# A change to a kernel

A Trainium2 kernel in raw Bass. Each change is traced through the code before it is run; then its result is given, and at the end why.

## The inputs

From the reference program:

~~~python
D_MODEL = 1024
BATCH = 1
SEQ = 1024
DEPTH = 1
CHUNK = 64
Q_BLOCK = 128
HEAD_DIM = D_MODEL // 16
NEG_INF = -1e30
H_A = 4
H_IDX = 4
D_IDX = HEAD_DIM // 2
TOPK_MAX = 256
H_B = 4
CONV_K = 4
H_C = 4
N_PREV_CHUNKS = 8
MAX_REL_PAST = 128
N_REL = CHUNK + MAX_REL_PAST
H_D = 4
DQ_D = HEAD_DIM // 2
W_A = H_A * HEAD_DIM
W_B = H_B * HEAD_DIM
W_C = H_C * HEAD_DIM
W_D = H_D * 2 * DQ_D
W_BRANCH = W_A
N_BRANCH = 4
COL_SIZES = (W_A, W_A, W_A, H_IDX * D_IDX, D_IDX, H_IDX,
             W_B, W_B, W_B, H_B, H_B, W_B,
             W_C, W_C, W_C,
             W_D, W_D, W_D)
C_IN = sum(COL_SIZES)
N_GROUPS = 4
EXPERTS_PER_GROUP = 8
N_EXPERTS = N_GROUPS * EXPERTS_PER_GROUP
TOP_K_INNER = 2
F_EXPERT = D_MODEL // 2
MOE_BLOCK = 128
kernel_name = 'hybrid_gated_dsa_mlstm_band_diffattn_hmoe'
_drawn_inputs = setup_inputs
def setup_inputs(seed: int = 0) -> dict:
    key = jax.random.key(seed)
    ks = jax.random.split(key, 24)
    f32 = jnp.float32
    nl = DEPTH
    def nrm(k, shape, scale):
        return jax.random.normal(k, shape, f32) * scale
    return {
        'x': nrm(ks[0], (BATCH, SEQ, D_MODEL), 1.0),
        'norm_mix_g': 1.0 + nrm(ks[1], (nl, D_MODEL), 0.01),
        'w_in': nrm(ks[2], (nl, D_MODEL, C_IN), D_MODEL ** -0.5),
        'conv_w': nrm(ks[3], (nl, CONV_K, 2 * W_B), CONV_K ** -0.5),
        'conv_b': nrm(ks[4], (nl, 2 * W_B), 0.01),
        'mlstm_i_bias': nrm(ks[5], (nl, H_B), 0.1),
        'mlstm_f_bias': jnp.linspace(3.0, 6.0, H_B, dtype=f32)[None, :] + nrm(ks[6], (nl, H_B), 0.1),
        'mlstm_norm_g': 1.0 + nrm(ks[7], (nl, W_B), 0.01),
        'relpos_bias': nrm(ks[8], (nl, H_C, N_REL), 0.1),
        'diff_lambda': nrm(ks[9], (nl, 4, DQ_D), 0.1),
        'diff_norm_g': 1.0 + nrm(ks[10], (nl, W_D), 0.01),
        'w_branch': nrm(ks[11], (nl, N_BRANCH, W_BRANCH, D_MODEL), W_BRANCH ** -0.5),
        'w_gate': nrm(ks[12], (nl, D_MODEL, N_BRANCH * D_MODEL), D_MODEL ** -0.5),
        'w_out': nrm(ks[13], (nl, D_MODEL, D_MODEL), (N_BRANCH * D_MODEL) ** -0.5),
        'norm_ffn_g': 1.0 + nrm(ks[14], (nl, D_MODEL), 0.01),
        'router_group_w': nrm(ks[15], (nl, D_MODEL, N_GROUPS), D_MODEL ** -0.5),
        'router_group_b': nrm(ks[16], (nl, N_GROUPS), 0.01),
        'router_expert_w': nrm(ks[17], (nl, D_MODEL, N_EXPERTS), D_MODEL ** -0.5),
        'router_expert_b': nrm(ks[18], (nl, N_EXPERTS), 0.01),
        'expert_w1': nrm(ks[19], (nl, N_EXPERTS, D_MODEL, F_EXPERT), D_MODEL ** -0.5),
        'expert_w3': nrm(ks[20], (nl, N_EXPERTS, D_MODEL, F_EXPERT), D_MODEL ** -0.5),
        'expert_w2': nrm(ks[21], (nl, N_EXPERTS, F_EXPERT, D_MODEL), F_EXPERT ** -0.5),
        'final_norm_g': 1.0 + nrm(ks[22], (D_MODEL,), 0.01),
    }
def setup_inputs(seed=0):
    import zlib
    import numpy as np
    out = dict(_drawn_inputs(seed))
    spreads = {}
    factors = {'norm_mix_g': 2.824,
     'conv_b': 27.349,
     'mlstm_i_bias': 64.0,
     'mlstm_norm_g': 45.869,
     'relpos_bias': 8.0,
     'diff_lambda': 4.0,
     'diff_norm_g': 27.688,
     'router_group_b': 31.801,
     'router_expert_b': 11.526,
     'final_norm_g': 31.862,
     'norm_ffn_g': 5.579}
    for name, (base, spread) in spreads.items():
        noise = np.random.default_rng([zlib.crc32(name.encode()), seed]).standard_normal(out[name].shape)
        drawn = base * np.exp(spread * noise) if base else spread * noise
        out[name] = jnp.asarray(drawn.astype(out[name].dtype))
    for name, factor in factors.items():
        out[name] = (out[name] * factor).astype(out[name].dtype)
    return out
~~~

## The kernel

This version passes the check below. Parts that the changes do not touch are left out, as marked.

~~~python
# ... lines 1 to 4 stand in the diff
F32R = mybir.dt.float32r
I32 = mybir.dt.int32
U32 = mybir.dt.uint32
ALU = mybir.AluOpType
ACT = mybir.ActivationFunctionType
AX = mybir.AxisListType
P = 128
SEQ = 1024
DM = 1024
NT = SEQ // P
KC = DM // P
CH = 64
HD = 64
NH = 4
W = NH * HD
DI = 32
# ... lines 21 to 23 left out
TAKEN = -3e38
# ... lines 25 to 27 left out
NG, EG, NE = 4, 8, 32
FE = 512
# ... lines 30 to 35 stand in the diff
NTT = 18
# ... lines 37 to 51 left out
    sem, count = chain
    def link(ins):
        count[0] += 1
        ins.then_inc(sem, 1)
        eng.wait_ge(sem, count[0])
    return link
def build(nc, a):
    ctx = ExitStack()
    with ctx:
        first = 16512
        ctx.enter_context(nc.sbuf_tensor("sbuf_room", [P, 207 * 256], F32))
        def sb(name, shape, at_kb, dt=F32):
            return nc.alloc_sbuf_tensor_at(name, shape, dt, offset=first + int(at_kb * KB))
        early = []
        def sem(name):
            return nc.alloc_semaphore(name=name)
# ... lines 68 to 70 left out
        def dram(name, shape, dt=F32):
            return nc.dram_tensor(name, shape, dt, kind="Internal").ap()
        s = Shared()
        s.sb, s.sem, s.dram = sb, sem, dram
        s.dve_chain, s.act_chain, s.pool_chain = ((sem(n), [0]) for n in ("dve_chain", "act_chain", "pool_chain"))
        s.psum = ctx.enter_context(nc.psum_tensor("psum", [P, 8, 512], F32))
        s.ident = sb("ident", [P, P], 204)
# ... lines 78 to 91 left out
        s.w_hi = [sb(f"w_hi_{i}", [P, KC, P], 179.25 + 4 * i, F32R) for i in range(2)]
# ... lines 93 to 113 left out
        def select(link, count):
            for b, k in half_steps[taken[0]:taken[0] + count]:
# ... lines 116 to 120 left out
                if k == 2 * TOPK // 8 - 1:
# ... lines 122 to 128 stand in the diff
        s.yT_back = dram("yT_back", [2, P, 2, SEQ])
        s.gate_pre = dram("gate_pre", [NGT, P, SEQ])
# ... lines 131 to 136 left out
        s.wb_hi = [sb(f"wb_hi{i}", [P, 4, 2, P], (200, 172)[i], F32R) for i in range(2)]
# ... lines 138 to 144 stand in the diff
            nc.release_semaphore(handle)
# ... lines 146 to 148 left out
        s.x2 = [sb(f"x2_{t}", [P, DM], 32 + 4 * t) for t in range(NT)]
        s.gates = sb("gates", [P, 2, NT], 202)
        s.row_of = sb("row_of", [P, 2 * NT], 202.125, I32)
# ... lines 152 to 158 stand in the diff
        s.ov_f = sb("ov_f", [1, 2, N_OV], 202.5)
        s.ov_i = sb("ov_i", [1, 2, N_OV], 202.75, I32)
        s.wa = [[sb(f"wa{j}_{q}", [P, 2, 2, FE], (96, 0)[j] + 8 * q) for q in range(4)] for j in range(2)]
        s.wd = [[sb(f"wd{j}_{q}", [P, 2, DM], 128 + 16 * j + 8 * q) for q in range(2)] for j in range(2)]
        s.wa_in = [[sem(f"wa_in{j}_{q}") for q in range(4)] for j in range(2)]
# ... lines 164 to 170 stand in the diff
        def load_a(eng, e, j, q, done=None):
            eng.dma_start(s.wa[j][q][:, :, :, :], a["expert_up"][bass.ds(e, 1), q].rearrange("o p c m n -> (o p) c m n")
                          ).then_inc(s.wa_in[j][q] if done is None else done, 16)
        def load_b(eng, e, j, q, done=None):
            eng.dma_start(s.wd[j][q][:, :, :], a["expert_down"][bass.ds(e, 1), q].rearrange("o p f n -> (o p) f n")
                          ).then_inc(s.wb_in[j][q] if done is None else done, 16)
        s.load_a, s.load_b = load_a, load_b
        s.sem = fresh_sem
        mix(nc, a, s)
        routing = route(nc, a, s)
        s.sem = late_sem
# ... lines 182 to 210 left out
    sb, sem, psum = s.sb, s.sem, s.psum
# ... lines 212 to 221 left out
    rows = [sb(f"rows{i}", [NH, SEQ], 64 + 4 * i) for i in range(4)]
    gain = sb("gain1", [P, DM], 187.25)
# ... lines 224 to 252 left out
    ident_ready, const_ready = sem("ident_ready"), sem("const_ready")
# ... lines 254 to 256 left out
    xT_ready, h_high, h_low = sem("xT_ready"), sem("h_high"), sem("h_low")
    tok_ready, tok_taken = sem("tok_ready"), sem("tok_taken")
# ... lines 259 to 280 left out
        first = i - i % 2
# ... lines 282 to 720 left out
            def turn(t):
                pe.wait_ge(normed, t + 1)
                for q in range(2):
                    n = 2 * t + q
                    if n >= 4:
                        pe.wait_ge(h_low, n - 3)
                    for c in range(4):
                        ins = nc.tensor.transpose(psum[:, n % 4, c * P:(c + 1) * P],
                                                  xs[:, t, (4 * q + c) * P:(4 * q + c + 1) * P], s.ident[:, :])
                    ins.then_inc(xT_ready, 1)
# ... lines 731 to 886 left out
    sb, sem, psum = s.sb, s.sem, s.psum
# ... lines 888 to 892 left out
    zeros = sb("zeros", [CAP, DM], 191.25)
# ... lines 894 to 922 left out
    scaled, inv_ready = sem("scaled"), sem("inv_ready")
# ... lines 924 to 1332 left out
            def turn(i):
                what, g0, ng, last = groups[i]
                for j in range(ng):
                    ins = nc.tensor.transpose(psum[:, 4 + i % 2, j * P:(j + 1) * P],
                                              pbuf[bufs(what)[0]][:, (g0 + j) * P:(g0 + j + 1) * P], s.ident[:, :])
                ins.then_inc(pt_ready, 1)
# ... lines 1339 to 1399 left out
    sb, sem, psum = s.sb, s.sem, s.psum
# ... lines 1401 to 1568 left out
def route(nc, a, s):
    sb, sem, psum = s.sb, s.sem, s.psum
    gain = sb("gain2", [P, DM], 160)
    h2 = [sb(f"h2_{i}", [P, DM], 164 + 4 * i) for i in range(2)]
    xT = [sb(f"x2T{i}", [P, KC, P], 192 + 4 * i) for i in range(2)]
    gain_col = sb("gain_col", [P, KC], 201.6875)
    rw = sb("rw", [P, KC, NG + NE], 200)
# ... lines 1576 to 1603 stand in the diff
    hot_ready, hot_used = sem("hot_ready"), sem("hot_used")
# ... lines 1605 to 1615 stand in the diff
                s.load_a(sp, 0, 0, 3)
# ... lines 1617 to 1636 stand in the diff
                           pattern=[[1, P]], channel_multiplier=-1).then_inc(const_ready, 1)
# ... lines 1638 to 1660 stand in the diff
            act.wait_ge(summed, t + 1)
            nc.scalar.activation(rms[:, t:t + 1], ssq[:, t:t + 1], ACT.Sqrt, bias=eps[:, 0:1],
                                 scale=1.0 / DM).then_inc(rooted, 1)
        def turned(t):
            for h in range(2):
                act.wait_ge(xT_ready, 2 * t + h + 1)
                if t >= 2 and h == 0:
# ... lines 1668 to 1673 stand in the diff
        turned(0)
        for t in range(2, NT):
# ... lines 1676 to 1692 stand in the diff
            dve.wait_ge(out_ready, 2 * t + h + 1)
# ... lines 1694 to 1697 left out
        def square(t):
            x2 = s.x2[t][:, :]
            dve.wait_ge(x2_ready, 2 * t + 2)
            if t >= 2:
                dve.wait_ge(h2_stored[t % 2], 16 * (t // 2))
            nc.vector.tensor_tensor_reduce(out=h2[t % 2][:, :], in0=x2, in1=x2, scale=1.0, scalar=0.0,
                                           op0=ALU.mult, op1=ALU.add, accum_out=ssq[:, t:t + 1]
# ... lines 1705 to 1721 stand in the diff
            if t:
                link(nc.vector.tensor_tensor(cum[:, t, :], cum[:, t - 1, :], both[:, t - 1, :], ALU.add))
# ... lines 1724 to 1761 stand in the diff
            for k in range(2):
                ins = nc.vector.tensor_tensor(picked[:, k, t0:t1, :], hot[:, k, t0:t1, :], pos, ALU.mult)
            link(ins)
            link(nc.vector.tensor_reduce(out=asg[:, 0, :, t0:t1], in_=picked[:, :, t0:t1, :], axis=AX.X,
                                         op=ALU.add))
            for k in range(2):
                ins = nc.vector.tensor_tensor(hot_c[:, k, t0:t1, :],
                                              iota_c[:, :].unsqueeze(1).to_broadcast([P, t1 - t0, CAP]),
                                              asg[:, 0, k, t0:t1].unsqueeze(2).to_broadcast([P, t1 - t0, CAP]),
                                              ALU.is_equal)
            ins.then_inc(hot_ready, 1)
# ... lines 1773 to 1789 left out
        for t in range(2):
            inverse(t)
# ... lines 1792 to 1797 stand in the diff
            inverse(t)
            if t < NT - 1:
                rows(t)
# ... lines 1801 to 1813 stand in the diff
# ... lines 1814 to 1816 left out
# ... lines 1817 to 1827 stand in the diff
            nc.tensor.matmul(at, triu[:, :], both[:, t0:t1, :].rearrange("p t e -> p (t e)"), start=True, stop=False)
            nc.tensor.matmul(at, ones[:, :], cum[:, t0:t1, :].rearrange("p t e -> p (t e)"), start=False,
                             stop=True).then_inc(pos_ready, 1)
# ... lines 1831 to 1837 left out
        def turn(t, h):
            pe.wait_ge(x2_ready, 2 * t + h + 1)
            if t:
                pe.wait_ge(xT_taken, 2 * t + h - 1)
            for c in range(4):
                k = 4 * h + c
                ins = nc.tensor.transpose(psum[:, 4 + h, c * P:(c + 1) * P],
                                          s.x2[t][:, k * P:(k + 1) * P], s.ident[:, :])
            ins.then_inc(xT_ready, 1)
        def logits(t, h):
            pe.wait_ge(xT_taken, 2 * t + h + 1)
            if h == 0 and t:
                pe.wait_ge(lg_taken, t)
            if h == 0 and t == 0:
                pe.wait_ge(rw_scaled, 1)
            for k in range(4 * h, 4 * h + 4):
                ins = nc.tensor.matmul(psum[:, 6, 0:NG + NE], xT[t % 2][:, k, :],
                                       rw[:, k, :], start=(k == 0), stop=(k == KC - 1))
            if h == 1:
                ins.then_inc(logits_ready, 1)
# ... lines 1858 to 1863 stand in the diff
        for t in range(2, NT):
            last = t - 1 if t > 2 else 0
            if t == NT - 1:
                pe.wait_ge(settled, 1)
# ... lines 1868 to 1874 left out
# ... lines 1875 to 1880 stand in the diff
                for h in range(2):
                    turn(1, h)
# ... lines 1883 to 1901 stand in the diff
        tokens(EARLY, NT).then_inc(hot_used, 1)
    return Engines(sync=sync, gpsimd=gpsimd, scalar=scalar, vector=vector, tensor=tensor)
def experts(nc, a, s):
    sb, sem, psum = s.sb, s.sem, s.psum
    wa, wb = s.wa, s.wd
    wa_lo, w_hi, xg, xg_in = s.wa_lo, s.w_ring, s.xg, s.xg_in
    wb_lo = [[sb(f"wb_lo{j}_{q}", [P, 2, DM], 128 + 16 * j + 8 * q, F32R) for q in range(2)] for j in range(2)]
    xT_hi = [sb(f"xT_hi{i}", [P, KC, CAP], 72 + 3 * i, F32R) for i in range(2)]
    xT_lo = [sb(f"xT_lo{i}", [P, KC, CAP], 80 + 3 * i, F32R) for i in range(2)]
# ... lines 1911 to 1916 left out
    late, asg = s.late, s.asg
# ... lines 1918 to 1925 left out
    table = sb("act_table", [P, 1], 203.875)
# ... lines 1927 to 1933 stand in the diff
    y_stored, y_half = s.y_stored, sem("y_half")
    ov = {n: sem("ov_" + n) for n in ("go", "idx", "rows", "weights", "xT", "xT_taken", "up", "glu", "half",
                                      "hid", "hT", "hT_taken", "y", "y_taken", "stored")}
    UP, Y = 4, 6
    def up_bank(i, j):
        return Y if isinstance(i, int) and (i, j) == (0, 0) else UP
# ... lines 1940 to 1949 stand in the diff
        for c in range(KC):
            ins = nc.tensor.transpose(psum[:, c // 4, (c % 4) * CAP:(c % 4 + 1) * CAP],
                                      xg[j][:, c * P:(c + 1) * P], s.ident[0:CAP, 0:CAP])
        return ins
# ... lines 1954 to 1958 left out
    def x_banks():
        return psum[:, 0:2, 0:4 * CAP]
    def x_flat(x):
        return x[:, :, :].rearrange("p (b c) n -> p b (c n)", b=2)
# ... lines 1963 to 1966 left out
    def hi_end(q):
        return wa_lo[0][q][:, :, :, :].rearrange("p c m n -> p (c m n)").rearrange("p (f n) -> p f n", f=2)
# ... lines 1969 to 1974 stand in the diff
# ... lines 1975 to 1979 left out
    def overflow(eng, body, before=None):
# ... lines 1981 to 1989 left out
    def sync(sp):
        def refill(i, j, up, down):
            if up:
                for q in range(4):
                    sp.wait_ge(a_used, i * 8 + (4 * j - 8 + q + 1))
                    s.load_a(sp, i * 2 + j, j, q)
            if down:
# ... lines 1997 to 2003 stand in the diff
                refill(i, j, True, True)
# ... lines 2005 to 2016 left out
    def gpsimd(pool):
        def rows(j, done):
            pool.indirect_dma_start(xg[j][:, :], None, s.h2_rows,
                                    bass.IndirectOffsetOnAxis(ap=idx[j][:, 0:1].bitcast(U32), axis=0)
                                    ).then_inc(done, 16)
# ... lines 2022 to 2035 left out
        def body(b):
# ... lines 2037 to 2041 left out
            pool.sem_inc(ov["go"], 1)
# ... lines 2043 to 2045 left out
# ... lines 2046 to 2052 stand in the diff
                    for m in range(2):
# ... lines 2054 to 2056 left out
            ins.then_inc(a_used, 1)
        def down(i, j, first, halves=range(2), end=False):
# ... lines 2059 to 2072 left out
            for q in halves:
# ... lines 2074 to 2078 left out
                w_h = hi_b(j, q)
                for c in range(2):
                    f = 2 * q + c
                    for r, (x, w) in enumerate(((t_hi, w_h), (t_hi, wb_lo[j][q]), (t_lo, w_h))):
                        for h in range(2):
                            ins = nc.tensor.matmul(psum[0:CAP, Y + h, :], x[:, f, :],
                                                   w[:, c, h * 512:(h + 1) * 512],
# ... lines 2086 to 2094 stand in the diff
                pe.wait_ge(hid_ready, 1)
                h_transposes().then_inc(hT_ready, 1)
            up(i, j, 1)
            if not last:
                pe.wait_ge(xg_in[1 - j], i * 16 + (16 + 16 * j))
                x_transposes(1 - j).then_inc(xT_ready, 1)
# ... lines 2101 to 2119 left out
        def body(b):
# ... lines 2121 to 2136 left out
                                           start=(f == 0), stop=(f == FT - 1))
# ... lines 2138 to 2149 stand in the diff
            act.wait_ge(s.wb_in[j][q], i * 16 + 16)
            sem_, value = used
# ... lines 2152 to 2168 left out
        def y_out(i, j, first):
# ... lines 2170 to 2172 left out
            nc.scalar.activation(yo[j][:, :], y_banks().rearrange("p a b -> p (a b)"),
                                 ACT.Copy).then_inc(y_taken, 1)
            act.wait_ge(y_taken, i * 2 + (j + 1))
            act.dma_start(s.ys[bass.ds((i * 2 + j) * CAP, CAP), :], yo[j][:, :]).then_inc(y_stored[j], 16)
        def body(i, j, start, last):
# ... lines 2178 to 2191 stand in the diff
                act.wait_ge(hid_ready, i * 2 + j)
            nc.scalar.activation(act_[:, :], psum[0:CAP, up_bank(i, j), :], ACT.Sigmoid).then_inc(glu_ready, 1)
# ... lines 2194 to 2219 left out
        def body(b):
# ... lines 2221 to 2225 left out
            nc.scalar.activation(h_flat(hT_ov), h_bank(), ACT.Copy).then_inc(ov["hT_taken"], 1)
            act.wait_ge(ov["y"], b + 1)
            nc.scalar.activation(yo[0][:, :], y_banks().rearrange("p a b -> p (a b)"),
                                 ACT.Copy).then_inc(ov["y_taken"], 1)
            act.wait_ge(ov["y_taken"], b + 1)
# ... lines 2231 to 2246 stand in the diff
            high = hi_end(q) if end else hi_b(j, q)
            nc.vector.tensor_tensor(wb_lo[j][q][:, :, :].rearrange("p f n -> p (f n)"),
# ... lines 2249 to 2258 stand in the diff
        def blocks_of_experts():
            dve.wait_ge(s.late_ready, 1)
# ... lines 2261 to 2277 left out
            link(nc.vector.tensor_tensor(hot2[:, :, :], late["e"][:, :].unsqueeze(1).to_broadcast(every),
                                         line(1).unsqueeze(2).to_broadcast(every), ALU.is_equal))
# ... lines 2280 to 2294 stand in the diff
# ... lines 2295 to 2303 left out
# ... lines 2304 to 2309 stand in the diff
# ... lines 2310 to 2318 left out
        link(nc.vector.tensor_reduce(out=line(2), in_=picked2[:, :, :], axis=AX.X, op=ALU.add))
        link(nc.vector.scalar_tensor_tensor(out=line(5), in0=line(3), scalar=float(NE - 1), in1=line(2),
                                            op0=ALU.add, op1=ALU.add))
# ... lines 2322 to 2324 left out
        link(nc.vector.scalar_tensor_tensor(out=line(7), in0=line(5), scalar=float(CAP), in1=line(4),
                                            op0=ALU.mult, op1=ALU.add))
# ... lines 2327 to 2330 left out
        link(nc.vector.tensor_reduce(out=s.ov_f[:, 0, :], in_=cmpj[:, :, :], axis=AX.X, op=ALU.add))
# ... lines 2332 to 2356 left out
    sb, sem = s.sb, s.sem
# ... lines 2358 to 2361 left out
    ssq, rms, eps = sb("ssq6", [P, NT], 203.75), sb("rms6", [P, NT], 203.78125), sb("eps6", [P, 1], 203.8125)
# ... lines 2363 to 2396 left out
        link = chained(dve, s.dve_chain)
# ... lines 2398 to 2420 left out
    col, at = {}, 0
    for n, z in sizes.items():
        col[n] = w[:, :, at:at + z]
# ... lines 2424 to 2466 left out
~~~

## The check

Each version is built for the chip and then run in the instruction-level simulator with its race detector on. The run must end, and the outputs must be finite and agree with the reference within bounds. A version can fail by a data race, a semaphore race, a deadlock, NaN or inf, wrong values, a read of memory that it has not written, or a refusal by the build. The simulator fills memory that was never written with NaN and refuses most reads of bytes that still belong to an earlier tile.

## Change 1, to the kernel above

~~~diff
--- before.py
+++ after.py
@@ -1,4 +1,5 @@
 from contextlib import ExitStack
+from functools import partial
 import concourse.bass as bass
 from concourse import mybir
 F32 = mybir.dt.float32
@@ -30,6 +31,8 @@
 FT = FE // P
 CAP = 96
 N_OV = (2 * SEQ - NE) // CAP
+EARLY = 6
+ZERO_ROW = EARLY * P
 SLOTS = (NE + N_OV) * CAP
 KB = 1024
 T_QI, T_KI, T_QB, T_KB, T_QC, T_KC, T_QA, T_KA, T_QD, T_KD = 0, 1, 2, 4, 6, 8, 10, 12, 14, 16
@@ -122,7 +125,7 @@
                     link(nc.vector.tensor_scalar(sc, sc, 0.5 * TAKEN, NEG, ALU.is_gt, ALU.mult))
                 taken[0] += 1
         s.select, s.taken = select, taken
-        s.h2_rows = dram("h2_rows", [SEQ, DM])
+        s.h2_rows = dram("h2_rows", [SEQ + 1, DM])
         s.shifted = dram("shifted", [P, NH, 768])
         s.negm_rows = dram("negm_rows", [NT, NH, P])
         s.spill = dram("spill", [2, P, 6 * SEQ])
@@ -138,7 +141,7 @@
         s.sem = early_sem
         project(nc, a, s)
         attend(nc, a, s)
-        s.sem = late_sem = sem
+        s.sem = late_sem = s.spare = sem
         fresh = [sem(f"fresh{i}") for i in range(48)]
         nc.clear_and_free_semaphores(early)
         for handle in fresh:
@@ -152,7 +155,7 @@
         s.tok_of = sb("tok_of", [CAP, NE + N_OV], 202.25, I32)
         s.totals = sb("totals", [P, NE], 203)
         s.asg = sb("asg", [P, 8, 2, NT], 203.125)
-        s.late_ready, s.gather_out = sem("late_ready"), sem("gather_out")
+        s.late_ready, s.routed = sem("late_ready"), sem("routed")
         s.late = {n: sb("late_" + n, shape, at) for n, shape, at in (
             ("e", [P, NE], 196), ("steps", [P, (SEQ - 1) // CAP], 196.125), ("b", [P, NE + N_OV + 1], 196.25),
             ("c", [P, CAP], 196.5), ("tok", [P, NT], 196.875))}
@@ -164,7 +167,8 @@
         s.wa_lo = [[sb(f"wa_lo{j}_{q}", [P, 2, 2, FE], (96, 0)[j] + 8 * q, F32R) for q in range(4)] for j in range(2)]
         s.w_ring = [sb(f"w_hi{i}", [P, 2048], 160 + 8 * i, F32R) for i in range(4)]
         s.xg = [sb(f"xg{i}", [CAP, DM], 64 + 4 * i) for i in range(2)]
-        s.a_high, s.a_low = sem("a_high"), sem("a_low")
+        s.a_high, s.a_low, s.a_used = sem("a_high"), sem("a_low"), sem("a_used")
+        s.w0_hi = [sb(f"w0_hi{q}", [P, 2048], 128 + 8 * q, F32R) for q in range(4)]
         s.xg_in = [sem(f"xg_in{i}") for i in range(2)]
         s.tok_ready = sem("slot_tokens")
         s.wb_in = [[sem(f"wb_in{j}_{q}") for q in range(2)] for j in range(2)]
@@ -1576,28 +1580,36 @@
     rb = sb("rb", [P, NG + NE], 201.25)
     ssq, rms = sb("ssq2", [P, NT], 201.5), sb("rms2", [P, NT], 201.5625)
     eps = sb("eps4", [P, 1], 201.625)
-    EARLY = 6
     hot_m, hot_c = sb("hot_m", [P, 2, NT, NE], 204.75, F32R), sb("hot_c", [P, 2, NT, CAP], 184, F32R)
     triu, ones = sb("triu", [P, P], 172), sb("ones", [P, P], 172.5)
     iota_e = sb("iota_e", [P, NE], 173)
-    iota_r = sb("iota_r", [P, NE], 173.125)
     iota_c = sb("iota_c", [P, CAP], 173.25)
     tok_id = sb("tok_id", [P, NT], 174)
     asg = s.asg
     v = sb("r_v", [P, 24, NT], 175.25)
-    lg = sb("lg", [P, NT, NG + NE], 176)
-    e1, t1, t2 = (sb(f"r_{n}", [P, NE], 177.25 + 0.125 * k) for k, n in enumerate(["e1", "t1", "t2"]))
+    PAD = 8 - NG
+    lg = sb("lg", [P, NT, PAD + NG + NE], 176)
+    e1 = sb("r_e1", [P, NE], 177.25)
+    top_g, top_e = sb("r_top_g", [P, 8], 177.375), sb("r_top_e", [P, 8], 177.40625)
+    at_g, at_e = sb("r_at_g", [P, 8], 177.4375, U32), sb("r_at_e", [P, 8], 177.46875, U32)
     g_d, g_e = sb("g_d", [P, NT, NG], 177.625), sb("g_e", [P, NT, NG], 177.75)
     og = sb("r_og", [P, NG], 177.875)
     hot = sb("r_hot", [P, 2, NT, NE], 178)
     both, cum = sb("r_both", [P, NT, NE], 180), sb("r_cum", [P, NT, NE], 181)
     tot = sb("r_tot", [P, NE], 182)
     picked = sb("r_picked", [P, 2, NT, NE], 190)
+    tok_z, iota_1 = sb("tok_z", [P, NT], 174.0625), sb("iota_1", [P, CAP], 174.125)
+    oh_late = [sb(f"oh_late{i}", [P, CAP], 174.5 + 0.375 * i) for i in range(2)]
+    oh_early, near = sb("oh_early", [P, EARLY, CAP], 120), sb("near", [P, NT], 182.25)
+    zeros = sb("zero_row", [P, DM // P], 177.9375)
+    blank = sb("blank", [P, 4 * CAP], 122.25, F32R)
+    tok0, xg0 = sb("tok0", [CAP, 1], 203.625, I32), sb("xg_early", [CAP, DM], 152)
     rw_in, gain_in = sem("rw_in"), sem("gain_in")
     out_ready, x2_ready, summed, rooted = sem("out_ready"), sem("x2_ready"), sem("summed4"), sem("rooted")
     h2_ready, h2_stored, xT_ready, xT_taken = sem("h2_ready"), [sem(f"h2_stored{i}") for i in range(2)], \
         sem("x2T_ready"), sem("x2T_taken")
     rw_scaled = sem("rw_scaled")
+    s.h2_stored = h2_stored
     logits_ready = sem("logits_ready")
     const_ready = sem("const_ready4")
     soft_in, soft_out, assigned, counted = sem("soft_in"), sem("soft_out"), sem("assigned"), sem("counted")
@@ -1605,11 +1617,18 @@
     totalled = sem("totalled")
     settled, pos_ready = sem("settled"), sem("pos_ready")
     lg_taken = sem("lg_taken")
+    inversed, oh_ready, tok0_summed, tok0_ready = (s.spare(n) for n in ("inversed", "oh_ready", "tok0_summed", "tok0_ready"))
+    scaled = s.spare("row_scaled")
+    blank_set = s.spare("blank_set")
+    zero_set, zero_stored = s.spare("zero_set"), s.spare("zero_stored")
     def sync(sp):
         sp.dma_start(gain[:, :], a["g_ffn"].partition_broadcast(P)).then_inc(gain_in, 16)
         sp.dma_start(rw[:, :, :], a["w_router"]).then_inc(rw_in, 16)
         sp.dma_start(rb[:, :], a["b_router"].partition_broadcast(P)).then_inc(rw_in, 16)
         sp.dma_start(gain_col[:, :], a["g_ffn_col"]).then_inc(rw_in, 16)
+        sp.wait_ge(zero_set, 1)
+        sp.dma_start(s.h2_rows[ZERO_ROW:ZERO_ROW + 1, :].rearrange("o (p n) -> (o p) n", p=P), zeros[:, :]
+                     ).then_inc(zero_stored, 16)
         for t in range(NT):
             if t == NT - 1:
                 sp.wait_ge(out_ready, 2 * NT)
@@ -1617,20 +1636,23 @@
                 for q in range(2):
                     s.load_a(sp, 1, 1, q)
             sp.wait_ge(h2_ready, t + 1)
-            sp.dma_start(s.h2_rows[t * P:(t + 1) * P, :], h2[t % 2][:, :]).then_inc(h2_stored[t % 2], 16)
+            row = t * P + (t >= EARLY)
+            sp.dma_start(s.h2_rows[row:row + P, :], h2[t % 2][:, :]).then_inc(h2_stored[t % 2], 16)
             if t in (1, 3, 5):
                 sp.wait_ge(out_ready, 2 * t + 2)
                 s.load_a(sp, 0, 0, t // 2)
-                if t < 5:
-                    s.load_b(sp, 0, 0, t // 2)
-                else:
-                    s.load_b(sp, 1, 1, 0)
-        sp.wait_ge(s.xg_in[0], 16)
         for q in range(2, 4):
             s.load_a(sp, 1, 1, q)
-        s.load_b(sp, 1, 1, 1)
+        for q in range(4):
+            sp.wait_ge(s.a_used, q + 1)
+            if q < 2:
+                s.load_b(sp, 0, 0, q)
+            s.load_a(sp, 2, 0, q)
+        for q in range(2):
+            s.load_b(sp, 1, 1, q)
     def gpsimd(pool):
         link = chained(pool, s.pool_chain)
+        pool.memset(zeros[:, :], 0.0).then_inc(zero_set, 1)
         pool.memset(eps[:, :], EPS).then_inc(const_ready, 1)
         link(pool.memset(triu[:, :], 1.0))
         pool.affine_select(out=triu[:, :], in_=triu[:, :], compare_op=ALU.is_gt, fill=0.0, base=0,
@@ -1638,23 +1660,39 @@
         pool.memset(ones[:, :], 1.0).then_inc(const_ready, 1)
         exact = dict(allow_small_or_imprecise_dtypes=True)
         pool.iota(iota_e[:, :], pattern=[[1, NE]], base=0, channel_multiplier=0, **exact)
-        pool.iota(iota_r[:, :], pattern=[[-1, NE]], base=NE, channel_multiplier=0, **exact)
+        pool.iota(tok_z[:, :], pattern=[[P, NT]], base=-ZERO_ROW, channel_multiplier=1, **exact)
+        pool.iota(iota_1[:, :], pattern=[[1, CAP]], base=1, channel_multiplier=0, **exact)
+        pool.memset(lg[:, :, 0:PAD], TAKEN)
         pool.iota(iota_c[:, :], pattern=[[1, CAP]], base=0, channel_multiplier=0, **exact)
-        pool.iota(tok_id[:, :], pattern=[[P, NT]], base=0, channel_multiplier=1, **exact).then_inc(const_ready, 1)
+        pool.iota(tok_id[:, 0:EARLY], pattern=[[P, EARLY]], base=0, channel_multiplier=1, **exact)
+        pool.iota(tok_id[:, EARLY:NT], pattern=[[P, NT - EARLY]], base=ZERO_ROW + 1, channel_multiplier=1, **exact
+                  ).then_inc(const_ready, 1)
+        pool.wait_ge(out_ready, 2 * EARLY + 2)
+        pool.memset(blank[:, :].bitcast(F32), 0.0).then_inc(blank_set, 1)
+        pool.wait_ge(tok0_ready, 1)
+        pool.wait_ge(zero_stored, 16)
+        for k in range(2):
+            pool.wait_ge(h2_stored[k], 16 * EARLY // 2)
+        pool.indirect_dma_start(xg0[:, :], None, s.h2_rows[0:ZERO_ROW + 1, :],
+                                bass.IndirectOffsetOnAxis(ap=tok0[:, 0:1].bitcast(U32), axis=0)
+                                ).then_inc(s.xg_in[0], 16)
+        pool.wait_ge(scaled, 1)
+        last = h2[(NT - 1) % 2][:, :]
+        pool.tensor_tensor(last, last, gain[:, :], ALU.mult).then_inc(h2_ready, 1)
         pool.wait_ge(s.tok_ready, 1)
-        for j in range(2):
-            pool.indirect_dma_start(s.xg[j][:, :], None, s.h2_rows,
-                                    bass.IndirectOffsetOnAxis(ap=s.tok_of[:, j:j + 1].bitcast(U32), axis=0)
-                                    ).then_inc(s.xg_in[j], 16)
-            if j == 0:
-                pool.sem_inc(s.gather_out, 1)
+        for k in range(2):
+            pool.wait_ge(h2_stored[k], 16 * NT // 2)
+        pool.indirect_dma_start(s.xg[1][:, :], None, s.h2_rows,
+                                bass.IndirectOffsetOnAxis(ap=s.tok_of[:, 1:2].bitcast(U32), axis=0)
+                                ).then_inc(s.xg_in[1], 16)
         pool.wait_ge(logits_ready, NT)
         late = s.late
         pool.iota(late["e"][:, :], pattern=[[1, NE]], base=0, channel_multiplier=0, **exact)
         pool.iota(late["steps"][:, :], pattern=[[CAP, (SEQ - 1) // CAP]], base=CAP, channel_multiplier=0, **exact)
         pool.iota(late["b"][:, :], pattern=[[1, NE + N_OV + 1]], base=0, channel_multiplier=0, **exact)
         pool.iota(late["c"][:, :], pattern=[[1, CAP]], base=0, channel_multiplier=0, **exact)
-        pool.iota(late["tok"][:, :], pattern=[[P, NT]], base=0, channel_multiplier=1, **exact
+        pool.iota(late["tok"][:, 0:EARLY], pattern=[[P, EARLY]], base=0, channel_multiplier=1, **exact)
+        pool.iota(late["tok"][:, EARLY:NT], pattern=[[P, NT - EARLY]], base=ZERO_ROW + 1, channel_multiplier=1, **exact
                   ).then_inc(s.late_ready, 1)
     def scalar(act):
         def root(t):
@@ -1668,6 +1706,10 @@
                     act.wait_ge(logits_ready, t - 1)
                 nc.scalar.activation(xT[t % 2][:, 4 * h:4 * h + 4, :].rearrange("p c n -> p (c n)"),
                                      psum[:, 4 + h, :], ACT.Copy).then_inc(xT_taken, 1)
+        def high0(q):
+            act.wait_ge(s.wa_in[0][q], 16)
+            nc.scalar.activation(s.w0_hi[q][:, :], s.wa[0][q][:, :, :, :].rearrange("p c m n -> p (c m n)"),
+                                 ACT.Copy).then_inc(s.a_high, 1)
         act.wait_ge(const_ready, 4)
         root(0)
         root(1)
@@ -1676,17 +1718,17 @@
             turned(t - 1)
             if t < NT - 1:
                 root(t)
+            if 3 <= t < 6:
+                high0(t - 3)
         turned(NT - 1)
         root(NT - 1)
+        act.wait_ge(inversed, 1)
+        nc.scalar.activation(h2[(NT - 1) % 2][:, :], s.x2[NT - 1][:, :], ACT.Copy, scale=rms[:, NT - 1:NT]
+                             ).then_inc(scaled, 1)
         act.wait_ge(soft_in, 1)
         nc.scalar.activation(g_e[:, :, :], g_d[:, :, :], ACT.Exp).then_inc(soft_out, 1)
         act.wait_ge(soft_in, 2)
         nc.scalar.activation(v[:, 6, :], v[:, 5, :], ACT.Exp).then_inc(soft_out, 1)
-        act.wait_ge(h2_ready, NT)
-        act.wait_ge(h2_stored[0], 16 * NT // 2)
-        act.wait_ge(s.wa_in[0][0], 16)
-        nc.scalar.activation(s.w_ring[0][:, :], s.wa[0][0][:, :, :, :].rearrange("p c m n -> p (c m n)"),
-                             ACT.Copy).then_inc(s.a_high, 1)
     def vector(dve):
         link = chained(dve, s.dve_chain)
         def add(t, h):
@@ -1705,17 +1747,22 @@
                                            ).then_inc(summed, 1)
         def inverse(t):
             dve.wait_ge(rooted, t + 1)
-            link(nc.vector.reciprocal(rms[:, t:t + 1], rms[:, t:t + 1]))
+            ins = nc.vector.reciprocal(rms[:, t:t + 1], rms[:, t:t + 1])
+            if t == NT - 1:
+                ins.then_inc(inversed, 1)
+                dve.wait_ge(inversed, 1)
+            else:
+                link(ins)
         def rows(t):
             if t == 0:
                 dve.wait_ge(gain_in, 16)
             nc.vector.scalar_tensor_tensor(out=h2[t % 2][:, :], in0=s.x2[t][:, :], scalar=rms[:, t:t + 1],
                                            in1=gain[:, :], op0=ALU.mult, op1=ALU.mult).then_inc(h2_ready, 1)
-        def first(x, n, top, m):
-            link(nc.vector.tensor_reduce(out=top, in_=x, axis=AX.X, op=ALU.max))
-            link(nc.vector.scalar_tensor_tensor(out=t2[:, 0:n], in0=x, scalar=top, in1=iota_r[:, 0:n],
-                                                op0=ALU.is_equal, op1=ALU.mult))
-            link(nc.vector.tensor_reduce(out=m, in_=t2[:, 0:n], axis=AX.X, op=ALU.max))
+        def low0(q):
+            dve.wait_ge(s.a_high, q + 1)
+            w = s.wa[0][q][:, :, :, :].rearrange("p c m n -> p (c m n)")
+            nc.vector.tensor_tensor(s.wa_lo[0][q][:, :, :, :].rearrange("p c m n -> p (c m n)"), w,
+                                    s.w0_hi[q][:, :].bitcast(F32), ALU.subtract).then_inc(s.a_low, 1)
         def choose(t):
             def col(k):
                 return v[:, k, t:t + 1]
@@ -1724,38 +1771,54 @@
             else:
                 link(nc.vector.memset(cum[:, 0, :], 0.0))
             dve.wait_ge(logits_ready, t + 1)
-            nc.vector.scalar_tensor_tensor(out=lg[:, t, :], in0=psum[:, 6, 0:NG + NE], scalar=rms[:, t:t + 1],
+            nc.vector.scalar_tensor_tensor(out=lg[:, t, PAD:], in0=psum[:, 6, 0:NG + NE], scalar=rms[:, t:t + 1],
                                            in1=rb[:, :], op0=ALU.mult, op1=ALU.add).then_inc(lg_taken, 1)
             dve.wait_ge(lg_taken, t + 1)
-            lgg, lge = lg[:, t, 0:NG], lg[:, t, NG:NG + NE]
-            first(lgg, NG, col(0), col(1))
-            link(nc.vector.tensor_scalar(og[:, :], t2[:, 0:NG], col(1), -1e30, ALU.not_equal, ALU.mult))
+            lgg, lge = lg[:, t, PAD:8], lg[:, t, 8:]
+            link(nc.vector.max(top_g[:, :], lg[:, t, 0:8]))
+            link(nc.vector.max_index(at_g[:, :], top_g[:, :], lg[:, t, 0:8]))
+            link(nc.vector.tensor_scalar(og[:, :], iota_e[:, PAD:8], at_g[:, 0:1], -1e30, ALU.not_equal, ALU.mult))
             link(nc.vector.tensor_tensor(e1[:, :].rearrange("p (g e) -> p g e", g=NG),
                                          lge.rearrange("p (g e) -> p g e", g=NG),
                                          og[:, :].unsqueeze(2).to_broadcast([P, NG, EG]), ALU.add))
-            first(e1[:, :], NE, col(3), col(1))
-            link(nc.vector.tensor_scalar(hot[:, 0, t, :], t2[:, :], col(1), None, ALU.is_equal))
-            link(nc.vector.scalar_tensor_tensor(out=e1[:, :], in0=hot[:, 0, t, :], scalar=-2e30, in1=e1[:, :],
-                                                op0=ALU.mult, op1=ALU.add))
-            first(e1[:, :], NE, col(4), col(1))
-            ins = nc.vector.scalar_tensor_tensor(out=both[:, t, :], in0=t2[:, :], scalar=col(1),
+            link(nc.vector.max(top_e[:, :], e1[:, :]))
+            link(nc.vector.max_index(at_e[:, :], top_e[:, :], e1[:, :]))
+            link(nc.vector.tensor_scalar(hot[:, 0, t, :], iota_e[:, :], at_e[:, 0:1], None, ALU.is_equal))
+            ins = nc.vector.scalar_tensor_tensor(out=both[:, t, :], in0=iota_e[:, :], scalar=at_e[:, 1:2],
                                                  in1=hot[:, 0, t, :], op0=ALU.is_equal, op1=ALU.add)
-            if t == EARLY - 1:
+            if t in (EARLY - 1, EARLY):
                 ins.then_inc(settled, 1)
             elif t == NT - 1:
                 ins.then_inc(assigned, 1)
             else:
                 link(ins)
-            link(nc.vector.tensor_scalar(hot[:, 1, t, :], t2[:, :], col(1), None, ALU.is_equal))
-            if t == EARLY - 1:
-                dve.wait_ge(settled, 1)
+            link(nc.vector.tensor_scalar(hot[:, 1, t, :], iota_e[:, :], at_e[:, 1:2], None, ALU.is_equal))
+            if t in (EARLY - 1, EARLY):
+                dve.wait_ge(settled, t - EARLY + 2)
             nc.vector.tensor_scalar(hot_m[:, :, t, :], hot[:, :, t, :], tok_id[:, t:t + 1], None, ALU.mult)
-            ins = nc.vector.tensor_tensor(g_d[:, t, :], lgg, col(0).to_broadcast([P, NG]), ALU.subtract)
+            if t == NT - 1:
+                near_slots(3, t)
+            ins = nc.vector.tensor_tensor(g_d[:, t, :], lgg, top_g[:, 0:1].to_broadcast([P, NG]), ALU.subtract)
             if t == NT - 1:
                 ins.then_inc(soft_in, 1)
-            ins = nc.vector.tensor_tensor(col(5), col(4), col(3), ALU.subtract)
+            ins = nc.vector.tensor_tensor(col(5), top_e[:, 1:2], top_e[:, 0:1], ALU.subtract)
             if t == NT - 1:
                 ins.then_inc(soft_in, 1)
+        def first_slots(n, t0, t1):
+            dve.wait_ge(pos_ready, n)
+            link(nc.vector.scalar_tensor_tensor(
+                out=near[:, t0:t1], in0=psum[:, 7, t0 * NE:t1 * NE].rearrange("p (t e) -> p t e", e=NE)[:, :, 0],
+                scalar=1.0, in1=both[:, t0:t1, 0], op0=ALU.add, op1=ALU.mult))
+        def early_slots():
+            first_slots(1, 0, EARLY)
+            nc.vector.tensor_tensor(oh_early[:, :, :],
+                                    iota_1[:, :].unsqueeze(1).to_broadcast([P, EARLY, CAP]),
+                                    near[:, 0:EARLY].unsqueeze(2).to_broadcast([P, EARLY, CAP]),
+                                    ALU.is_equal).then_inc(oh_ready, 1)
+        def near_slots(n, t):
+            first_slots(n, t, t + 1)
+            nc.vector.tensor_scalar(oh_late[t - EARLY][:, :], iota_1[:, :], near[:, t:t + 1], None,
+                                    ALU.is_equal).then_inc(oh_ready, 1)
         def place(n, t0, t1):
             dve.wait_ge(pos_ready, n)
             pos = psum[:, 7, t0 * NE:t1 * NE].rearrange("p (t e) -> p t e", e=NE)
@@ -1792,6 +1855,12 @@
             rows(t)
         for t in range(2, NT):
             add(t, 0)
+            if 4 <= t < 7:
+                low0(t - 4)
+            if t == NT - 1:
+                dve.wait_ge(tok0_summed, 1)
+                nc.vector.tensor_scalar(tok0[:, :], psum[0:CAP, 7, 384:385], float(ZERO_ROW), None, ALU.add
+                                        ).then_inc(tok0_ready, 1)
             choose(t - 1 if t > 2 else 0)
             add(t, 1)
             square(t)
@@ -1801,13 +1870,17 @@
             if t == 2:
                 choose(1)
             if t == EARLY:
+                early_slots()
                 place(1, 0, EARLY)
                 numbers(0, EARLY)
+        near_slots(2, EARLY)
         choose(NT - 1)
-        rows(NT - 1)
         dve.wait_ge(assigned, 1)
         nc.vector.tensor_tensor(tot[:, :], cum[:, NT - 1, :], both[:, NT - 1, :], ALU.add).then_inc(totalled, 1)
-        place(2, EARLY, NT)
+        place(3, EARLY, NT)
+        s.x_low(dve, 0, 0)
+        dve.wait_ge(hot_used, 1)
+        nc.vector.tensor_copy(s.tok_of[:, 0:NE], psum[0:CAP, 5, 0:NE]).then_inc(s.tok_ready, 1)
         dve.wait_ge(soft_out, 2)
         link(nc.vector.tensor_reduce(out=v[:, 2, :], in_=g_e[:, :, :], axis=AX.X, op=ALU.add))
         link(nc.vector.reciprocal(v[:, 2, :], v[:, 2, :]))
@@ -1817,11 +1890,7 @@
         link(nc.vector.tensor_tensor(s.gates[:, 1, :], s.gates[:, 0, :], v[:, 6, :], ALU.mult))
         numbers(EARLY, NT)
         dve.wait_ge(counted, 1)
-        link(nc.vector.tensor_copy(s.totals[:, :], psum[:, 4, 0:NE]))
-        for k in range(2):
-            dve.wait_ge(h2_stored[k], 16 * NT // 2)
-        dve.wait_ge(hot_used, 1)
-        nc.vector.tensor_copy(s.tok_of[:, 0:NE], psum[0:CAP, 5, 0:NE]).then_inc(s.tok_ready, 1)
+        nc.vector.tensor_copy(s.totals[:, :], psum[:, 4, 0:NE]).then_inc(s.routed, 1)
     def tensor(pe):
         def positions(t0, t1):
             at = psum[:, 7, t0 * NE:t1 * NE]
@@ -1858,6 +1927,22 @@
         def turned_logits(t):
             for h in range(2):
                 logits(t, h)
+        def early_tokens():
+            pe.wait_ge(oh_ready, 1)
+            pe.wait_ge(hot_ready, 1)
+            for t in range(EARLY):
+                ins = nc.tensor.matmul(psum[0:CAP, 7, 384:385], oh_early[:, t, :], tok_z[:, t:t + 1],
+                                       start=(t == 0), stop=(t == EARLY - 1))
+            ins.then_inc(tok0_summed, 1)
+            pe.wait_ge(blank_set, 1)
+            for b in range(2):
+                nc.tensor.matmul(psum[:, b, 0:4 * CAP], hot_m[:, 0, 0:4, :].rearrange("p t e -> p (t e)"),
+                                 blank[:, :], start=True, stop=False)
+        def first_rows(rows, hots, stop=False):
+            for c in range(KC):
+                ins = nc.tensor.matmul(psum[:, c // 4, (c % 4) * CAP:(c % 4 + 1) * CAP],
+                                       rows[:, c * P:(c + 1) * P], hots, start=False, stop=(stop and c % 4 == 3))
+            return ins
         for t in range(2):
             for h in range(2):
                 project_out(t, h, (KC - 1,))
@@ -1875,6 +1960,8 @@
             for h in range(2):
                 turn(last, h)
             project_out(t, 1, (0, 1))
+            if t == NT - 1:
+                early_tokens()
             turned_logits(last)
             project_out(t, 1, range(2, KC - 2))
             if t == 2:
@@ -1883,19 +1970,30 @@
             if t == NT - 1:
                 turn(t, 0)
             project_out(t, 1, (KC - 2, KC - 1))
-        logits(NT - 1, 0)
-        turn(NT - 1, 1)
-        logits(NT - 1, 1)
         def tokens(t0, t1):
             for k in range(2):
                 for t in range(t0, t1):
                     ins = nc.tensor.matmul(psum[0:CAP, 5, 0:NE], hot_c[:, k, t, :], hot_m[:, k, t, :],
                                            start=(k == 0 and t == 0), stop=(k == 1 and t == NT - 1))
             return ins
+        logits(NT - 1, 0)
+        turn(NT - 1, 1)
+        pe.wait_ge(tok0_ready, 1)
+        pe.wait_ge(settled, 2)
+        positions(EARLY, EARLY + 1)
+        logits(NT - 1, 1)
+        pe.wait_ge(s.xg_in[0], 16)
+        first_rows(xg0, s.ident[0:CAP, 0:CAP])
+        pe.wait_ge(oh_ready, 2)
+        pe.wait_ge(h2_ready, EARLY + 1)
+        first_rows(h2[EARLY % 2], oh_late[0][:, :])
+        pe.wait_ge(assigned, 1)
+        positions(EARLY + 1, NT)
+        pe.wait_ge(oh_ready, 3)
+        pe.wait_ge(h2_ready, NT)
+        first_rows(h2[(EARLY + 1) % 2], oh_late[1][:, :], stop=True).then_inc(s.x_turned, 1)
         pe.wait_ge(hot_ready, 1)
         tokens(0, EARLY)
-        pe.wait_ge(assigned, 1)
-        positions(EARLY, NT)
         pe.wait_ge(totalled, 1)
         nc.tensor.matmul(psum[:, 4, 0:NE], ones[:, :], tot[:, :], start=True, stop=True).then_inc(counted, 1)
         pe.wait_ge(hot_ready, 2)
@@ -1927,7 +2025,7 @@
     idx_set, idx_seen = sem("idx_set"), sem("idx_seen")
     xT_ready, xT_high, xT_low = sem("xT_ready5"), sem("xT_high"), sem("xT_low")
     s.x_turned, s.rows_set = xT_ready, sem("rows_set")
-    a_high, a_low, a_used = s.a_high, s.a_low, sem("a_used")
+    a_high, a_low, a_used = s.a_high, s.a_low, s.a_used
     b_high, b_low, b_used = sem("b_high"), sem("b_low"), sem("b_used")
     glu_ready, glu_half, hid_ready = sem("glu_ready"), sem("glu_half"), sem("hid_ready")
     hT_ready, hT_high, hT_low, y_taken = sem("hT_ready"), sem("hT_high"), sem("hT_low"), sem("y_taken")
@@ -1940,10 +2038,13 @@
     Y_END = 0
     hT_of = {False: (hT_hi, hT_lo), True: (xT_hi[0], xT_lo[0])}
     w_first = sb("w_first", [P, 2048], 88, F32R)
-    def hi_a(j, q, first=False):
-        if first:
-            return w_first[:, :].rearrange("p (c m n) -> p c m n", c=2, m=2)
-        return w_hi[(6 * j + q) % 4][:, :].rearrange("p (c m n) -> p c m n", c=2, m=2)
+    def hi_a(i, j, q):
+        at = w_hi[(6 * j + q) % 4]
+        if isinstance(i, int) and (i, j) == (0, 0):
+            at = s.w0_hi[q]
+        elif isinstance(i, int) and (i, j, q) == (0, 1, 0):
+            at = w_first
+        return at[:, :].rearrange("p (c m n) -> p c m n", c=2, m=2)
     def hi_b(j, q):
         return w_hi[(6 * (j + 1) + 4 + q) % 4][:, :].rearrange("p (f n) -> p f n", f=2)
     def x_transposes(j):
@@ -1969,6 +2070,11 @@
     def y_banks(end=False):
         at = Y_END if end else Y
         return psum[0:CAP, at:at + 2, :]
+    def x_low(dve, i, j):
+        dve.wait_ge(xT_high, i * 2 + (j + 1))
+        nc.vector.tensor_tensor(x_flat(xT_lo[j]), x_banks(), x_flat(xT_hi[j]).bitcast(F32),
+                                ALU.subtract).then_inc(xT_low, 1)
+    s.x_low = x_low
     def loop(eng, body):
         for j in range(2):
             body(0, j, j == 0, False)
@@ -1997,7 +2103,6 @@
                 for q in range(2):
                     sp.wait_ge(b_used, i * 4 + (2 * j - 6 + q + 1))
                     s.load_b(sp, i * 2 + (j - 1), 1 - j, q)
-        refill(1, 0, True, False)
         refill(1, 1, True, True)
         with sp.Fori(2, NE // 2) as i:
             for j in range(2):
@@ -2046,7 +2151,7 @@
     def tensor(pe):
         def up(i, j, q):
             pe.wait_ge(a_low, i * 8 + (4 * j + q + 1))
-            w_h = hi_a(j, q, isinstance(i, int) and (i, j, q) == (0, 1, 0))
+            w_h = hi_a(i, j, q)
             for c in range(2):
                 k = 2 * q + c
                 for x, w in ((xT_hi[j], w_h), (xT_hi[j], wa_lo[j][q]), (xT_lo[j], w_h)):
@@ -2086,9 +2191,6 @@
                                                    start=(f == 0 and r == 0), stop=(f == FT - 1 and r == 2))
                 ins.then_inc(b_used, 1)
         def body(i, j, start, last):
-            if start:
-                pe.wait_ge(xg_in[0], 16)
-                x_transposes(0).then_inc(xT_ready, 1)
             pe.wait_ge(xT_low, i * 2 + (j + 1))
             up(i, j, 0)
             if isinstance(i, int) and (i, j) == (0, 1):
@@ -2138,12 +2240,12 @@
             ins.then_inc(ov["y"], 1)
         overflow(pe, body, before)
     def scalar(act):
-        def high_a(i, j, q, used=None, first=False):
+        def high_a(i, j, q, used=None):
             act.wait_ge(s.wa_in[j][q], i * 16 + 16)
             if used is not None:
                 sem_, value = used
                 act.wait_ge(sem_, value)
-            nc.scalar.activation(hi_a(j, q, first).rearrange("p c m n -> p (c m n)"),
+            nc.scalar.activation(hi_a(i, j, q).rearrange("p c m n -> p (c m n)"),
                                  wa[j][q][:, :, :, :].rearrange("p c m n -> p (c m n)"),
                                  ACT.Copy).then_inc(a_high, 1)
         def high_b(i, j, q, used, end=False):
@@ -2178,14 +2280,14 @@
             early = isinstance(i, int) and i == 0
             late = isinstance(i, int) and i == NE // 2 - 1
             if start:
-                act.wait_ge(s.tok_ready, 1)
-                for q in range(1, 3):
-                    high_a(0, 0, q)
-                nc.scalar.activation(table[:, :], s.totals[:, 0:1], ACT.Sigmoid)
                 x_high(0, 0, True)
                 high_a(0, 0, 3)
-                high_a(0, 1, 0, first=True)
+                high_a(0, 1, 0)
+                act.wait_ge(s.routed, 1)
+                nc.scalar.activation(table[:, :], s.totals[:, 0:1], ACT.Sigmoid)
                 x_high(0, 1, True)
+                for k in range(2):
+                    act.wait_ge(s.h2_stored[k], 16 * NT // 2)
             ni, nj = (i, 1) if j == 0 else (i + 1, 0)
             act.wait_ge(a_used, i * 8 + (4 * j + 4))
             if not start:
@@ -2231,16 +2333,16 @@
             act.dma_start(s.ys[bass.ds((b + NE) * CAP, CAP), :], yo[0][:, :]).then_inc(ov["stored"], 16)
         overflow(act, body, before)
     def vector(dve):
+        x_low = partial(s.x_low, dve)
         def glu(half, value, at=UP):
             nc.vector.tensor_tensor(act_[:, :], psum[0:CAP, at, :], act_[:, :], ALU.mult).then_inc(half, 1)
             dve.wait_ge(half, value)
             return nc.vector.tensor_tensor(hid[:, :], psum[0:CAP, at + 1, :], act_[:, :], ALU.mult)
         def low_a(i, j, q):
-            first = isinstance(i, int) and (i, j, q) == (0, 1, 0)
             dve.wait_ge(a_high, i * 8 + (4 * j + q + 1))
             nc.vector.tensor_tensor(wa_lo[j][q][:, :, :, :].rearrange("p c m n -> p (c m n)"),
                                     wa[j][q][:, :, :, :].rearrange("p c m n -> p (c m n)"),
-                                    hi_a(j, q, first).rearrange("p c m n -> p (c m n)").bitcast(F32),
+                                    hi_a(i, j, q).rearrange("p c m n -> p (c m n)").bitcast(F32),
                                     ALU.subtract).then_inc(a_low, 1)
         def low_b(i, j, q, end=False):
             dve.wait_ge(b_high, i * 4 + (2 * j + q + 1))
@@ -2249,10 +2351,6 @@
                                     wb[j][q][:, :, :].rearrange("p f n -> p (f n)"),
                                     high.rearrange("p f n -> p (f n)").bitcast(F32),
                                     ALU.subtract).then_inc(b_low, 1)
-        def x_low(i, j):
-            dve.wait_ge(xT_high, i * 2 + (j + 1))
-            nc.vector.tensor_tensor(x_flat(xT_lo[j]), x_banks(), x_flat(xT_hi[j]).bitcast(F32),
-                                    ALU.subtract).then_inc(xT_low, 1)
         link = chained(dve, s.dve_chain)
         def line(r):
             return asg[:, r, :, :].rearrange("p k t -> p (k t)")
@@ -2280,15 +2378,9 @@
         def body(i, j, start, last):
             end = isinstance(i, int) and i == NE // 2 - 1
             if start:
-                dve.wait_ge(s.gather_out, 1)
-                low_a(0, 0, 0)
-                low_a(0, 0, 1)
-                x_low(0, 0)
-                low_a(0, 0, 2)
                 low_a(0, 0, 3)
                 low_a(0, 1, 0)
                 x_low(0, 1)
-                blocks_of_experts()
             ni, nj = (i, 1) if j == 0 else (i + 1, 0)
             dve.wait_ge(glu_ready, i * 2 + (j + 1))
             if not start:
@@ -2304,6 +2396,7 @@
             nc.vector.tensor_tensor(h_flat(t_lo), h_bank(), h_flat(t_hi).bitcast(F32),
                                     ALU.subtract).then_inc(hT_low, 1)
             if last:
+                blocks_of_experts()
                 return
             for q in range(2):
                 low_b(i, j, q)
~~~

### Trace

1. Hunks, in order.
   - Import of `partial`; module constants `EARLY`=6, `ZERO_ROW`=768.
   - `h2_rows` gains one row; `s.spare`; `routed` replaces `gather_out`; `a_used` moves to build; `w0_hi[0..3]` at 128 to 160 KB.
   - Route buffers: padded `lg`, `top_*`, `at_*`, `tok_z`, `iota_1`, `oh_late`, `oh_early`, `near`, `zeros`, `blank`, `tok0`, `xg0`; eight spare semaphores.
   - sync: zero row stored, rows shifted, loads of `wa`/`wd` moved.
   - gpsimd: new constants, early gather, last `h2` multiply.
   - scalar: `high0`, scaled copy of `x2[7]`.
   - vector: `low0`, `max`/`max_index` routing, `near_slots`, `tok0`, `x_low(0,0)`, earlier `tok_of`.
   - tensor: `early_tokens` (banks 7, 0, 1), `first_rows` (0, 1), positions split.
   - experts: `hi_a(i, j, q)`, x transposes of expert 0 removed, `blocks_of_experts` moved to the last body.

2. Small buffers. `lg`: 8·40·4 = 1280 B, 176 to 177.25, then `e1` to 177.375, and four 32 B tiles to 177.5. `zeros` 177.9375 to 177.96875, between `og` and `hot` at 178. `tok_z` 174.0625, `iota_1` 174.125 to 174.5, `oh_late` 174.5 to 175.25, where `v` starts. `near` at 182.25 follows `tot`, which ends at 182.125. `asg` ends at 203.625, where `tok0` starts. No overlap.

3. Large aliases. `oh_early` 120 to 122.25 and `blank` to 123.75 lie in `wa[0][3]` (120 to 128). Does the load of that tile run over them? It follows `sp.wait_ge(out_ready, 2 * NT)`. The sixteenth `out_ready` comes from a matmul issued after `early_tokens()` on PE, and the Trainium skill's TensorE page says matmuls complete in program order. Closed. The first writes follow `out_ready` 14 (Pool's wait; DVE's `add(6,1)`). The earlier load pattern, 8 KB after each pair of tiles, fits 4 KB per tile freed; the earlier occupant's lines are left out.

4. `w0_hi[q]` at 128+8q: `high0(q)` waits `wa_in[0][q]`, whose load follows `out_ready` 4q+4. The old code loaded `wd[0][0..1]` and `wd[1][0]` there at those same points. `xg0` (152 to 156) aliases `w0_hi[3]`. That copy is `high_a(0, 0, 3)`, after `x_high(0, 0, True)`, which follows `x_turned`; PE has read `xg0` by then. `load_b(sp, 0, 0, q)` waits `a_used` q+1, and `load_b(sp, 1, 1, q)` comes after `a_used` 4, so every read of `w0_hi` is over. Closed.

5. Token rows. Tile t<6 stores at 128t, and t≥6 at 128t+1; the maximum row is 1024 of 1025. `tok_id` and `late["tok"]` use base 769 for the late part, which agrees. `tok_z` is token−768, so `tok0` = sum+768, and an empty slot gives 768, the zero row. The Pool gather waits `tok0_ready`, `zero_stored` 16 and both `h2_stored` at 48. Could tile 6's store fill the 48 early? `square(6)` waits `h2_stored[0]` 48 before `rows(6)`, so no.

6. Top-k. `lg[:, t, 0:8]` is four pads of −3e38 plus four groups; the index is 4 to 7 and `iota_e[:, PAD:8]` holds 4 to 7. Every other group gets −1e30, so the first two of `max` over 32 come from the chosen group. The uint32 pointer scalars `at_g[:, 0:1]` and `at_e[:, 1:2]`: the Trainium skill's DVE scalar operand page says uint32 is converted on load, probed exact. Each `max` and `max_index` is linked.

7. Bank 7. `early_tokens` waits `hot_ready` 1, raised after `place(1, 0, EARLY)` read the bank. It writes column 384, beyond the positions' 256. DVE reads it after `tok0_summed`; PE's `positions(6, 7)` waits `tok0_ready`. `near_slots(2, 6)` precedes `assigned`, on which `positions(7, 8)` waits. `start=True` clears bits, not data, so columns of finished groups survive. `place(3, 6, 8)` needs `pos_ready` 3, the third group. Closed.

8. Banks 0 and 1. Are they free at t=7? The initial loop finishes four projections, and `early_tokens` comes behind `oh_ready` 1, after `add(6,1)`. The projection's bank line is left out; a split by t%2 and h would put t=7 in banks 2 and 3. The blank matmul (128 by 384, zero product since `hot_m` tiles 0 to 3 are finite) sets every bit on 384 columns. `first_rows` then adds with `start=False`: gathered early rows, then tile 6 and tile 7 through one-hot `oh_late`. `near` = (position+1)·member and `iota_1` = 1..96, so nonmembers and positions past 96 match nothing. Each slot receives one row.

9. `h2` at the end. `h2_ready` reaches 7 by `rows(6)`; the eighth comes from Pool. Could Pool's increment meet a wait for 7? Pool waits `scaled`, from ACT after `inversed`, from DVE at `inverse(7)`, which is issued after `rows(6)` and many chained waits. Ordered. ACT rewrites `h2[1]` after `square(7)`, which waited the store of tile 5.

10. Deadlock at t=5 and 7. `high0(2)` on ACT t=5 needs sync at t=5: `h2_ready` 6, from `rows(5)`, which needs `root(5)`, issued before `high0(2)`; `low0(1)` on DVE needs `high0(1)` from ACT t=4. At t=7 PE issues `early_tokens` needing DVE's t=6 place; that needs `positions(0, 6)`, earlier on PE. DVE then waits `tok0_summed`; `add(7,0)` is already past, so PE's `turn(7, 0)` proceeds. `inverse(7)` needs `turned(7)`, which needs `turn(7, 1)`, held only by `x2_ready` 16 and earlier events. `near_slots(3, 7)` waits `pos_ready` 3 after raising `assigned`. No cycle.

11. Handover. DVE `s.x_low(dve, 0, 0)` waits ACT's `x_high`, which needs `x_turned`; ACT's waits before it are `soft_in` 1 and 2, raised in `choose(7)`. PE goes on to `tokens` without DVE's `x_low`. PE `up(0, 0, 0)` writes banks 6 and 7 after `xT_low` 1; DVE's printed reads of both are earlier. `numbers` follows `x_low`, with its body left out. Banks 4 and 5 are written by `up(0, 1, ...)` after `xT_low` 2, later on DVE than the `totals` and `tok_of` copies.

12. Ring slots 160 to 192 hold route temporaries. ACT waits `routed` and both `h2_stored` at 64 before the ring copies that follow. `gain` was read before the last store, `hot_c` before `hot_used`, and `zeros` before the early gather.

13. Counts: `xg_in[0]` gets 16 early, so the wait for 32 meets the next gather; `xT_ready` 1 now comes from `first_rows`; the sync loop's `a_used` q+1 equals the old `refill(1, 0)` value, with e=2. In `scalar` and `vector`, `start` handles only q=3 and (0,1,0), since 0 to 2 are done.

14. `blocks_of_experts` runs in the last body. Its `late` tiles (196 to 197) sit above the ring; its temporaries' addresses and the waiters on its results are in left-out lines. Printed code shows no wait in the loop on it, and overflow comes after the loop.

15. No printed line yields a fault. The riskiest new access is the shared use of banks 0 and 1 and of `xg0` under `w0_hi[3]`, closed by `pe.wait_ge(oh_ready, 1)` and by the `x_turned` increment ahead of `high_a(0, 0, 3)`. Remaining doubt lies in the moved `blocks_of_experts` and the semaphore total. The forecast is a pass.

Verdict before the run: it passes the check (chance of passing: 75 in 100).

### Result

The version passed the check. It also gave the right result on a Trainium2 chip.

## Why change 1 passed

A near version was refused by the build:

~~~text
AssertionError: memset: ap has dtype dt.float32r, which MEMSET cannot write (the compiler back end fails NEFF generation with NCC_IXCG864, an ISA check); memset a float32 bitcast of the access pattern instead, ap.bitcast(dt.float32), which fills it with the constant's float32 bits (a float32r matmul truncates the low 12 mantissa bits of whatever the tile holds)
  line 2557, in kernel: build(nc, aps)
  line 194, in build: @block.gpsimd
  line 196, in _: routing.gpsimd(pool)
  line 1671, in gpsimd: pool.memset(blank[:, :], 0.0).then_inc(blank_set, 1)
~~~

From that version to this one:

~~~diff
--- before.py
+++ after.py
@@ -1669,5 +1669,5 @@
                   ).then_inc(const_ready, 1)
         pool.wait_ge(out_ready, 2 * EARLY + 2)
-        pool.memset(blank[:, :], 0.0).then_inc(blank_set, 1)
+        pool.memset(blank[:, :].bitcast(F32), 0.0).then_inc(blank_set, 1)
         pool.wait_ge(tok0_ready, 1)
         pool.wait_ge(zero_stored, 16)
@@ -1942,5 +1942,5 @@
             for c in range(KC):
                 ins = nc.tensor.matmul(psum[:, c // 4, (c % 4) * CAP:(c % 4 + 1) * CAP],
-                                       rows[:, c * P:(c + 1) * P], hots, start=False, stop=stop)
+                                       rows[:, c * P:(c + 1) * P], hots, start=False, stop=(stop and c % 4 == 3))
             return ins
         for t in range(2):
~~~

The place where the change could most easily break is the new sum in banks 0 and 1. Each matmul of `first_rows` has `start=False`, and three groups of rows must add into the same 384 columns of each bank. What keeps it right is the opening matmul against `blank` with `start=True`: by the Trainium skill's PSUM page it clears the bits of the bank, overwrites and sets the bits of its columns, so each later matmul adds to a sum that began at zero. That needs `blank` to hold zeros before PE reads it, which `pe.wait_ge(blank_set, 1)` orders.

The near version was refused at that very fill: `pool.memset(blank[:, :], 0.0)`. `blank` is declared `F32R`, and the message states the rule: MEMSET cannot write float32r, and a float32 bitcast of the access pattern is to be filled instead. This version writes `blank[:, :].bitcast(F32)`. Zero has no low mantissa bits to lose, so the float32r matmul reads exact zeros.

The second differing line sets `stop` only where `c % 4 == 3`, the last write of each bank. The message does not speak of it, and the skill says that `last_mm` has no observable effect on hardware. The build refusal says nothing of how the near version would have run.

The trace in hindsight. The forecast was right; step 8 decided it, with the zeroing matmul and the `start=False` sums. In step 10 the phrase "`add(7,0)` is already past" holds: in the vector loop `add(t, 0)` comes before the `tok0_summed` wait. 

The trace never asked whether Pool may write `blank` as float32r, the one legality question that refused the near version. Steps 3, 8, 11 and 14 rested on left-out lines: the earlier occupant, the projection's banks, the body of `numbers`, and the temporaries of `blocks_of_experts`. The simulator pass and the right result on the chip leave no failure from those doubts or from the semaphore total in the runs made.

To carry over. When a change adds a tile declared float32r for a matmul, check that each instruction filling it may write that dtype: a memset needs a float32 bitcast. When it opens a PSUM sum with a zero matmul, check that the fill is ordered before it and that every later matmul has `start=False`.
